# Rebalancing the attention normalisation, the rotary embedding and the per-head key scaling across Vector, Scalar and GpSimd

A Trainium2 kernel in Tile, reviewed for correctness before it was run.

## The reference

~~~python
import jax, jax.numpy as jnp
from jax import lax
import numpy as np
D_MODEL = 1024
BATCH = 1
SEQ = 512
DEPTH = 4
CHUNK = 64
QBLOCK = 128
ROPE_THETA = 10000.0
EPS = 1e-6
N_MIXERS = 3
N_A = (DEPTH + 2) // 3
N_B = (DEPTH + 1) // 3
N_C = DEPTH // 3
A_WIDTH = D_MODEL
CONV_WIDTH = 3
B_HEADS = 16
B_HEAD_DIM = 64
B_WIDTH = B_HEADS * B_HEAD_DIM
IDX_HEADS = 8
IDX_DIM = 64
IDX_ROPE_DIM = 32
TOPK_MAX = 256
B_IN_COLS = 4 * B_WIDTH + IDX_HEADS * IDX_DIM + IDX_DIM + IDX_HEADS
C_HEADS = 16
C_Q_LORA = 384
C_KV_LORA = 256
C_NOPE = 64
C_ROPE = 32
C_V = 64
C_QK = C_NOPE + C_ROPE
C_WIDTH = C_HEADS * C_V
C_IN_COLS = C_Q_LORA + C_KV_LORA + C_ROPE + C_WIDTH
kernel_name = "hybrid_conv_dsa_mla_stream_encoder"
def rmsnorm(x, g):
    xf = x.astype(jnp.float32)
    y = xf * lax.rsqrt(jnp.mean(xf * xf, axis=-1, keepdims=True) + EPS)
    return (y * g.astype(jnp.float32)).astype(x.dtype)
def rope(x, pos):
    d = x.shape[-1]
    half = d // 2
    inv = ROPE_THETA ** (-jnp.arange(half, dtype=jnp.float32) / half)
    ang = pos.astype(jnp.float32)[..., None] * inv
    cos = jnp.cos(ang)[:, :, None, :]
    sin = jnp.sin(ang)[:, :, None, :]
    xf = x.astype(jnp.float32)
    x1, x2 = xf[..., :half], xf[..., half:]
    out = jnp.concatenate([x1 * cos - x2 * sin, x2 * cos + x1 * sin], axis=-1)
    return out.astype(x.dtype)
def chunk_visible(q_pos, k_pos):
    return (k_pos // CHUNK)[None, :] <= (q_pos // CHUNK)[:, None]
def short_conv_mixer(xn, w_in, conv_w, conv_b, w_out):
    bg, cg, hv, z = jnp.split(xn @ w_in, 4, axis=-1)
    u = cg * hv
    y = lax.conv_general_dilated(
        u, conv_w[:, None, :].astype(u.dtype), window_strides=(1,),
        padding=[(CONV_WIDTH - 1, 0)], dimension_numbers=("NWC", "WIO", "NWC"),
        feature_group_count=A_WIDTH) + conv_b
    return (bg * y * jax.nn.silu(z)) @ w_out
def dsa_mixer(xn, positions, w_in, q_norm, k_norm, w_out):
    bsz, seq, _ = xn.shape
    cuts = np.cumsum([B_WIDTH, B_WIDTH, B_WIDTH, B_WIDTH, IDX_HEADS * IDX_DIM, IDX_DIM]).tolist()
    q, k, v, z, qi, ki, wi = jnp.split(xn @ w_in, cuts, axis=-1)
    q = rope(rmsnorm(q.reshape(bsz, seq, B_HEADS, B_HEAD_DIM), q_norm), positions)
    k = rope(rmsnorm(k.reshape(bsz, seq, B_HEADS, B_HEAD_DIM), k_norm), positions)
    v = v.reshape(bsz, seq, B_HEADS, B_HEAD_DIM)
    qi = qi.reshape(bsz, seq, IDX_HEADS, IDX_DIM)
    qi = jnp.concatenate([rope(qi[..., :IDX_ROPE_DIM], positions), qi[..., IDX_ROPE_DIM:]], axis=-1)
    ki = ki[:, :, None, :]
    ki = jnp.concatenate([rope(ki[..., :IDX_ROPE_DIM], positions), ki[..., IDX_ROPE_DIM:]], axis=-1)[:, :, 0, :]
    wi = wi * (IDX_HEADS ** -0.5 * IDX_DIM ** -0.5)
    topk = min(TOPK_MAX, seq // 4)
    nb = seq // QBLOCK
    scale = B_HEAD_DIM ** -0.5
    def blocks(t):
        return t.reshape((bsz * nb, QBLOCK) + t.shape[2:])
    bidx = jnp.repeat(jnp.arange(bsz, dtype=jnp.int32), nb)
    qstart = jnp.tile(jnp.arange(nb, dtype=jnp.int32) * QBLOCK, bsz)
    k_pos = jnp.arange(seq, dtype=jnp.int32)
    def attend(args):
        q_b, qi_b, w_b, b, q0 = args
        k_b, v_b, ki_b = k[b], v[b], ki[b]
        rel = jax.nn.relu(jnp.einsum("qhd,sd->qhs", qi_b, ki_b).astype(jnp.float32))
        score = jnp.einsum("qh,qhs->qs", w_b.astype(jnp.float32), rel)
        q_pos = q0 + jnp.arange(QBLOCK, dtype=jnp.int32)
        score = jnp.where(chunk_visible(q_pos, k_pos), score, -jnp.inf)
        top_val, top_idx = lax.top_k(score, topk)
        valid = jnp.isfinite(top_val)
        k_sel = k_b[top_idx]
        v_sel = v_b[top_idx]
        logits = jnp.einsum("qhd,qkhd->qhk", q_b, k_sel).astype(jnp.float32) * scale
        logits = jnp.where(valid[:, None, :], logits, -jnp.inf)
        p = jax.nn.softmax(logits, axis=-1).astype(v_sel.dtype)
        return jnp.einsum("qhk,qkhd->qhd", p, v_sel)
    o = lax.map(attend, (blocks(q), blocks(qi), blocks(wi), bidx, qstart))
    o = o.reshape(bsz, seq, B_WIDTH)
    return (o * jax.nn.silu(z)) @ w_out
def dense_chunk_attention(q, k, v, scale):
    bsz, seq, heads, dqk = q.shape
    nb = seq // QBLOCK
    qb = q.reshape(bsz, nb, QBLOCK, heads, dqk).transpose(1, 0, 2, 3, 4)
    starts = jnp.arange(nb, dtype=jnp.int32) * QBLOCK
    k_pos = jnp.arange(seq, dtype=jnp.int32)
    def attend(args):
        q_b, q0 = args
        logits = jnp.einsum("bqhd,bshd->bhqs", q_b, k).astype(jnp.float32) * scale
        mask = chunk_visible(q0 + jnp.arange(QBLOCK, dtype=jnp.int32), k_pos)
        logits = jnp.where(mask[None, None], logits, -jnp.inf)
        p = jax.nn.softmax(logits, axis=-1).astype(v.dtype)
        return jnp.einsum("bhqs,bshd->bqhd", p, v)
    o = lax.map(attend, (qb, starts))
    return o.transpose(1, 0, 2, 3, 4).reshape(bsz, seq, heads, v.shape[-1])
def mla_mixer(xn, positions, w_in, q_lat_norm, kv_lat_norm, w_uq, w_ukv, q_norm, k_norm, w_out):
    bsz, seq, _ = xn.shape
    cuts = np.cumsum([C_Q_LORA, C_KV_LORA, C_ROPE]).tolist()
    cq, ckv, kr, z = jnp.split(xn @ w_in, cuts, axis=-1)
    q = (rmsnorm(cq, q_lat_norm) @ w_uq).reshape(bsz, seq, C_HEADS, C_QK)
    kv = (rmsnorm(ckv, kv_lat_norm) @ w_ukv).reshape(bsz, seq, C_HEADS, C_NOPE + C_V)
    k_nope, v = kv[..., :C_NOPE], kv[..., C_NOPE:]
    k = jnp.concatenate([k_nope, jnp.broadcast_to(kr[:, :, None, :], (bsz, seq, C_HEADS, C_ROPE))], axis=-1)
    q = rmsnorm(q, q_norm)
    k = rmsnorm(k, k_norm)
    q = jnp.concatenate([q[..., :C_NOPE], rope(q[..., C_NOPE:], positions)], axis=-1)
    k = jnp.concatenate([k[..., :C_NOPE], rope(k[..., C_NOPE:], positions)], axis=-1)
    o = dense_chunk_attention(q, k, v, C_QK ** -0.5).reshape(bsz, seq, C_WIDTH)
    return (o * jax.nn.silu(z)) @ w_out
def setup_inputs(seed: int = 0) -> dict:
    key = jax.random.key(seed)
    ks = iter(jax.random.split(key, 32))
    f32 = jnp.float32
    def dense(shape, fan_in):
        return jax.random.normal(next(ks), shape, f32) * fan_in ** -0.5
    def gain(shape):
        return 1.0 + 0.02 * jax.random.normal(next(ks), shape, f32)
    x = jax.random.normal(next(ks), (BATCH, SEQ, D_MODEL), f32)
    offset = jax.random.randint(next(ks), (BATCH,), 0, 64, dtype=jnp.int32) * CHUNK
    positions = offset[:, None] + jnp.arange(SEQ, dtype=jnp.int32)[None, :]
    return {
        "x": x,
        "positions": positions,
        "a_norm": gain((N_A, D_MODEL)),
        "a_w_in": dense((N_A, D_MODEL, 4 * A_WIDTH), D_MODEL),
        "a_conv_w": dense((N_A, CONV_WIDTH, A_WIDTH), CONV_WIDTH),
        "a_conv_b": 0.02 * jax.random.normal(next(ks), (N_A, A_WIDTH), f32),
        "a_w_out": dense((N_A, A_WIDTH, D_MODEL), A_WIDTH),
        "b_norm": gain((N_B, D_MODEL)),
        "b_w_in": dense((N_B, D_MODEL, B_IN_COLS), D_MODEL),
        "b_q_norm": gain((N_B, B_HEAD_DIM)),
        "b_k_norm": gain((N_B, B_HEAD_DIM)),
        "b_w_out": dense((N_B, B_WIDTH, D_MODEL), B_WIDTH),
        "c_norm": gain((N_C, D_MODEL)),
        "c_w_in": dense((N_C, D_MODEL, C_IN_COLS), D_MODEL),
        "c_q_lat_norm": gain((N_C, C_Q_LORA)),
        "c_kv_lat_norm": gain((N_C, C_KV_LORA)),
        "c_w_uq": dense((N_C, C_Q_LORA, C_HEADS * C_QK), C_Q_LORA),
        "c_w_ukv": dense((N_C, C_KV_LORA, C_HEADS * (C_NOPE + C_V)), C_KV_LORA),
        "c_q_norm": gain((N_C, C_QK)),
        "c_k_norm": gain((N_C, C_QK)),
        "c_w_out": dense((N_C, C_WIDTH, D_MODEL), C_WIDTH),
    }
def reference(x, positions, a_norm, a_w_in, a_conv_w, a_conv_b, a_w_out,
              b_norm, b_w_in, b_q_norm, b_k_norm, b_w_out,
              c_norm, c_w_in, c_q_lat_norm, c_kv_lat_norm, c_w_uq, c_w_ukv, c_q_norm, c_k_norm, c_w_out):
    for i in range(DEPTH):
        kind, j = i % N_MIXERS, i // N_MIXERS
        if kind == 0:
            y = short_conv_mixer(rmsnorm(x, a_norm[j]), a_w_in[j], a_conv_w[j], a_conv_b[j], a_w_out[j])
        elif kind == 1:
            y = dsa_mixer(rmsnorm(x, b_norm[j]), positions, b_w_in[j], b_q_norm[j], b_k_norm[j], b_w_out[j])
        else:
            y = mla_mixer(rmsnorm(x, c_norm[j]), positions, c_w_in[j], c_q_lat_norm[j], c_kv_lat_norm[j],
                          c_w_uq[j], c_w_ukv[j], c_q_norm[j], c_k_norm[j], c_w_out[j])
        x = x + y
    return x
_drawn_inputs = setup_inputs
def setup_inputs(seed=0):
    import zlib
    import numpy as np
    out = dict(_drawn_inputs(seed))
    spreads = {}
    factors = {'a_conv_b': 2.956,
     'b_norm': 4.54,
     'b_q_norm': 8.0,
     'b_k_norm': 8.0,
     'c_norm': 8.0,
     'c_q_lat_norm': 8.0,
     'c_kv_lat_norm': 8.0,
     'c_q_norm': 8.0,
     'c_k_norm': 8.0}
    for name, (base, spread) in spreads.items():
        noise = np.random.default_rng([zlib.crc32(name.encode()), seed]).standard_normal(out[name].shape)
        drawn = base * np.exp(spread * noise) if base else spread * noise
        out[name] = __import__('jax').numpy.asarray(drawn.astype(out[name].dtype))
    for name, factor in factors.items():
        out[name] = (out[name] * factor).astype(out[name].dtype)
    return out
~~~

## The kernel before

This version passed the check below.

Parts that the change does not touch are left out, as marked.

~~~python
import math
from contextlib import ExitStack
import numpy as np
import concourse.bass as bass
import concourse.tile as tile
from concourse import mybir
from concourse._compat import with_exitstack
F32 = mybir.dt.float32
F32R = mybir.dt.float32r
I32 = mybir.dt.int32
AF = mybir.ActivationFunctionType
OP = mybir.AluOpType
AX = mybir.AxisListType
P = 128
S = 512
D = 1024
NK = D // P
NT = S // P
EPS = 1e-6
TOPK = 128
NEG = -1.0e30
GONE = -3.0e38
B_SCALE = 64 ** -0.5
C_SCALE = 96 ** -0.5
W_SCALE = 8 ** -0.5 * 64 ** -0.5
INV = [1.0, 0.7498942017555237, 0.5623413324356079, 0.4216965138912201, 0.3162277638912201,
# ... lines 27 to 33 left out
TWO_PI = 2.0 * math.pi
# ... lines 35 to 43 left out
BIG_PARTS = _parts(TWO_PI * 65536, 11, 3)
PI_PARTS = _parts(TWO_PI, 8, 5)
MAGIC = 12582912.0
# ... lines 47 to 51 left out
def encoder(ctx: ExitStack, tc: tile.TileContext, a, out, depth=4):
    nc = tc.nc
    sb = ctx.enter_context(tc.tile_pool(name="sb", bufs=1))
    ps = ctx.enter_context(tc.tile_pool(name="ps", bufs=3, space=bass.MemoryType.PSUM))
    act_e, dve, pool, pe = nc.scalar, nc.vector, nc.gpsimd, nc.tensor
    def const(shape, name, dtype=F32):
        return sb.tile(shape, dtype, name=name, bufs=1)
    BUFS = {"gt": 2, "rp": 5, "T": 18, "v": 4, "gate": 10, "p": 6, "pt": 4, "qk": 4, "xh": NK, "xl": NK,
            "raw": 3, "whi": 4, "wlo": 4}
    BANKS = {"pj": 2, "pt": 2, "o": 1, "tr": 1}
    def tile_of(tag, name, shape=(P, S), dtype=F32):
        return sb.tile(list(shape), dtype, name=name, tag=tag, bufs=BUFS[tag])
    def wk(name, shape=(P, S), dtype=F32):
        return tile_of("rp", name, shape, dtype)
    def tiny(name, n, dtype=F32, tag="tiny"):
        return sb.tile([P, n], dtype, name=name, tag=tag, bufs=24)
    def bank(name, tag):
        return ps.tile([P, S], F32, name=name, tag=tag, bufs=BANKS[tag])
    def two_banks(name):
        b = ps.tile([P, 2, S], F32, name=name, tag="s", bufs=1)
        return [b[:, 0], b[:, 1]]
    def banks_of(name, which):
        if which % 2 == 0:
            return [bank(name, "pj") for _ in range(2)] + two_banks(name)
# ... lines 76 to 127 left out
    X = [sb.tile([P, S], F32, name=f"x{k}", tag="x", bufs=NK) for k in range(NK)]
# ... lines 129 to 156 left out
    GN = {}
# ... lines 158 to 162 left out
    RW = {}
# ... lines 164 to 202 left out
    pool.memset(minus_half, -0.5)
    def small_rsqrt(v, n, scale, out=None):
        m = tiny("mean", n)
        pool.tensor_scalar(m, v, scale, EPS, op0=OP.mult, op1=OP.add)
# ... lines 207 to 209 left out
    def products(o, l, r, first, last):
# ... lines 211 to 213 left out
        clock[0] += 0.00125 * max(256, o.shape[1])
    def side_by_side(outs, ls, rs):
        for i, (x, y) in enumerate(((0, 0), (0, 1), (1, 0))):
            for o, l, r in zip(outs, ls, rs):
# ... lines 218 to 256 left out
    class Split:
        def __init__(self, gain):
            self.gain, self.act = gain, []
        def __call__(self, k):
            while len(self.act) <= k:
                self.more()
            return self.act[k]
        def more(self):
            k = len(self.act)
            hi = tile_of("xh", "xh", dtype=F32R)
            lo = tile_of("xl", "xl", dtype=F32R)
            g = self.gain[:, k:k + 1]
            act_e.activation(hi, X[k], AF.Copy, scale=g)
            dve.scalar_tensor_tensor(lo, X[k], g, hi.bitcast(F32), op0=OP.mult, op1=OP.subtract)
            self.act.append((hi, lo))
        def sums(self):
            acc = None
            for k in range(NK):
                sq = wk("sq")
                act_e.activation(sq, X[k], AF.Square)
                if acc is not None:
                    new = wk("acc")
                    e = dve if k >= NK - 2 else pool
                    e.tensor_tensor(out=new, in0=acc, in1=sq, op=OP.add)
                    sq = new
                acc = sq
            return acc
    def token_sums(acc):
        p = bank("sums", "tr")
        for t in range(NT):
            nc.tensor.matmul(p[:, t:t + 1], acc[:, t * P:(t + 1) * P], ones[:, 0:1], start=True, stop=True)
        clock[0] += 1.5
        return p
    def rstd(act):
        p = token_sums(act.sums())
        v = tiny("var", NT)
        dve.tensor_copy(v, p[:, :NT])
        r = sb.tile([P, NT], F32, name="rtok", tag="rtok", bufs=2)
# ... lines 295 to 301 left out
        R = sb.tile([P, S], F32, name="R", tag="R", bufs=1)
        q = bank("rb", "tr")
        for i in range(2):
            pe.matmul(q, ones_r, d[i], start=i == 0, stop=i == 1)
        clock[0] += 0.45
        act_e.activation(R, q, AF.Copy)
        return r, R
    def wide_rstd(act):
        q = bank("rb", "tr")
        x = act.sums()
        hi, lo = wk("sh", dtype=F32R), wk("sl", dtype=F32R)
        act_e.activation(hi, x, AF.Copy)
        dve.tensor_tensor(lo, x, hi.bitcast(F32), op=OP.subtract)
        for i, y in enumerate((hi, lo)):
            pe.matmul(q, ones_r, y, start=i == 0, stop=i == 1)
        clock[0] += 0.45
        v = wk("var")
        dve.tensor_scalar(v, q, 1.0 / D, EPS, op0=OP.mult, op1=OP.add)
        R = sb.tile([P, S], F32, name="R", tag="R", bufs=1)
        rsqrt(v, lambda name, dtype=F32: wk(name, dtype=dtype), R)
        return R
    def half_silu(z, R, out_):
        zr = tile_of("gt", "zr")
        dve.scalar_tensor_tensor(zr, z, 0.5, R, op0=OP.mult, op1=OP.mult)
        th = tile_of("gt", "th")
        act_e.activation(th, zr, AF.Tanh)
        dve.scalar_tensor_tensor(out_, th, 1.0, zr, op0=OP.add, op1=OP.mult)
    def residual(f, b, last):
        if last:
            o = wk("out")
            dve.tensor_tensor(o, b, X[f], op=OP.add)
            nc.sync.dma_start(out[:, f, :], o)
        else:
            dve.tensor_tensor(X[f], b, X[f], op=OP.add)
    def project_out(groups, act, last=False):
        f = 0
        for i, g in enumerate(groups):
            nb = g.n // P
            banks = banks_of("po", i + 1) if nb == 4 else [bank("po", ["pj", "pt"][i % 2])]
            run(features(g, act, lambda j, b, f=f: residual(f + j, b, last), banks))
            f += nb
    def layer_a(j, last):
# ... lines 344 to 346 left out
        G = []
        def mixer(f, banks):
            if f == 0:
                st["R2"] = tile_of("v", "R2")
                pool.tensor_tensor(out=st["R2"], in0=st["R"], in1=st["R"], op=OP.mult)
            R, R2 = st["R"], st["R2"]
            bg, cg, hv, z = banks
# ... lines 354 to 357 left out
            y = tile_of("gate", "y")
            act_e.activation(y, u, AF.Identity, scale=taps[:, 16 + f:17 + f], bias=cb[:, f:f + 1])
            s = tile_of("gate", "s")
            half_silu(z, R, s)
            dve.scalar_tensor_tensor(y[:, 1:], u[:, :S - 1], taps[:, 8 + f:9 + f], y[:, 1:],
                                           op0=OP.mult, op1=OP.add)
            dve.scalar_tensor_tensor(y[:, 2:], u[:, :S - 2], taps[:, f:f + 1], y[:, 2:],
                                           op0=OP.mult, op1=OP.add)
            b2 = tile_of("gate", "b2")
            dve.tensor_tensor(b2, bg, R, op=OP.mult)
            m = tile_of("gate", "m")
            pool.tensor_tensor(out=m, in0=b2, in1=s, op=OP.mult)
            g = tile_of("gate", "ga")
            dve.tensor_tensor(g, m, y, op=OP.mult)
            hi = tile_of("T", "ghi", dtype=F32R)
            lo = tile_of("T", "glo", dtype=F32R)
            act_e.activation(hi, g, AF.Copy)
            dve.tensor_tensor(out=lo, in0=g, in1=hi.bitcast(F32), op=OP.subtract)
            G.append((hi, lo))
        for f in range(8):
            banks = banks_of("pa", f)
            for i, _ in enumerate(features(a[f"a_in{j}"][f], act, lambda i, b: None, banks)):
                if f == 0 and i == 5:
# ... lines 381 to 387 left out
    def angles():
# ... lines 389 to 393 left out
        for period, parts in ((TWO_PI * 65536, BIG_PARTS), (TWO_PI, PI_PARTS)):
            n = tile_of("T", "turns", (P, NT, 32))
            dve.tensor_scalar(n, r, 1.0 / period, MAGIC, op0=OP.mult, op1=OP.add)
            dve.tensor_scalar(n, n, MAGIC, None, op0=OP.subtract)
            for c in parts:
                q = tile_of("T", "ang", (P, NT, 32))
                dve.scalar_tensor_tensor(q, n, -c, r, op0=OP.mult, op1=OP.add)
                r = q
        w = tile_of("T", "wrap", (P, NT, 32))
        dve.tensor_scalar(w, r, math.pi * (1 - 1e-7), -math.pi * (1 - 1e-7), op0=OP.min, op1=OP.max)
        sn = const([P, NT, 32], "sin")
        act_e.activation(sn, w, AF.Sin)
        m = tile_of("T", "mag", (P, NT, 32))
        dve.scalar_tensor_tensor(m, w, -1.0, w, op0=OP.mult, op1=OP.max)
        h = tile_of("T", "quarter", (P, NT, 32))
        dve.tensor_scalar(h, m, -1.0, math.pi / 2, op0=OP.mult, op1=OP.add)
        cs = const([P, NT, 32], "cos")
        act_e.activation(cs, h, AF.Sin)
        return sn, cs
    def rope_table(sn, cs, half, g, name):
        step = 32 // half
        if name is None:
            both = sb.tile([P, 2, NT, 2, half], F32, name="table", tag="table", bufs=2)
        else:
            both = const([P, 2, NT, 2, half], name)
        C, T = both[:, 0], both[:, 1]
        for i in range(2):
            sgn = -1.0 if i == 0 else 1.0
            if g is None:
                dve.tensor_copy(C[:, :, i], cs[:, :, ::step])
                dve.tensor_scalar(T[:, :, i], sn[:, :, ::step], sgn, None, op0=OP.mult)
            else:
                mine = g[:, None, half * i:half * (i + 1)].to_broadcast([P, NT, half])
                other = g[:, None, half * (1 - i):half * (2 - i)].to_broadcast([P, NT, half])
                dve.tensor_tensor(C[:, :, i], cs[:, :, ::step], mine, op=OP.mult)
                dve.scalar_tensor_tensor(T[:, :, i], sn[:, :, ::step], sgn, other, op0=OP.mult, op1=OP.mult)
        return C, T
    def rotate(o, x, C, T):
        A, B, half = x.shape[1], x.shape[2], x.shape[4]
        pa = tile_of("rp", "ropea", (P, A, B, 2 * half))
        xf = x.rearrange("p a b i j -> p a b (i j)")
        pool.tensor_tensor(out=pa, in0=xf, in1=C.rearrange("p a i j -> p a (i j)")[:, :, None]
                                .to_broadcast([P, A, B, 2 * half]), op=OP.mult)
        pb = tile_of("rp", "ropeb", (P, A, B, 2, half))
        for i in range(2):
            dve.tensor_tensor(pb[:, :, :, i], x[:, :, :, 1 - i],
                                    T[:, :, None, i].to_broadcast([P, A, B, half]), op=OP.mult)
        dve.tensor_tensor(o.rearrange("p a b i j -> p a b (i j)"), pa,
                                pb.rearrange("p a b i j -> p a b (i j)"), op=OP.add)
    turns, early_turns = [0], [True]
    def to_features(dst, src, n):
        turns[0] += 1
        p = bank("tr", "o" if early_turns[0] and turns[0] % 2 else "tr")
        for t in range(NT):
            pe.transpose(p[:n, t * P:(t + 1) * P], src(t), ident)
        clock[0] += 0.45
        if isinstance(dst, list):
            act_e.activation(dst[0], p, AF.Copy)
            dve.tensor_tensor(dst[1], p, dst[0].bitcast(F32), op=OP.subtract)
        else:
            copy(dst[:n], p[:n])
    class Filler:
        def __init__(self, parts):
            self.parts, self.done, self.at = parts, 0.0, 0
        def step(self):
            while self.at < len(self.parts):
                before = clock[0]
                try:
                    next(self.parts[self.at])
                except StopIteration:
                    self.at += 1
                    continue
                self.done += clock[0] - before
                return True
            return False
        def to(self, cost):
            while self.done < cost and self.step():
                pass
        def through(self, part):
            while self.at <= part and self.step():
                pass
    def attention(jobs, filler):
        early_turns[0] = False
        chunks = []
        for j in jobs:
            mine = [(j, e, ts) for ts in ([0, 1], [2], [3]) for e in range(2)]
            for i, c in enumerate(mine):
                chunks.append(c + (j["fill"][0] + (j["fill"][1] - j["fill"][0]) * (i + 1) / len(mine),))
        stage, soft, wide, outs = {}, {}, {}, {}
        def parts(ts):
            o = 0
            for t in ts:
                yield t, slice(o, o + (t + 1) * P)
                o += (t + 1) * P
        def scores(c):
            j, _, ts = chunks[c][:3]
            if ts[0] == 0:
                filler.through(j["after"])
            banks = two_banks("s")
            n = len(ts)
            for t, w in parts(ts):
                j["scores"]([b[:, w] for b in banks], t)
            ps_ = [tile_of("p", "p") for _ in range(2)]
            mn = [tiny("mn", n, tag="small") for _ in range(2)]
            sm = [tiny("sum", n, tag="small") for _ in range(2)]
            for e in range(2):
                p = ps_[e]
                for i, (t, w) in enumerate(parts(ts)):
                    dve.tensor_tensor_reduce(out=p[:, w], in0=banks[e][:, w], in1=j["masks"](t), scale=j["qs"](e, t),
                                             scalar=-GONE, op0=OP.add, op1=OP.min, accum_out=mn[e][:, i:i + 1])
                for i, (t, w) in enumerate(parts(ts)):
                    act_e.activation(p[:, w], p[:, w], AF.Exp, bias=mn[e][:, i:i + 1], scale=-1.0,
                                     accum_out=sm[e][:, i:i + 1])
                stage[c + e] = p, sm[e]
        def normalise(c):
            ts = chunks[c][2]
            p, sm = stage.pop(c)
            rc = tiny("rc", len(ts), tag="small")
            dve.reciprocal(rc, sm)
            for i, (t, w) in enumerate(parts(ts)):
                dve.tensor_scalar(p[:, w], p[:, w], rc[:, i:i + 1], None, op0=OP.mult)
            soft[c] = p
        def turn(c):
            j, e, ts = chunks[c][:3]
            p = soft.pop(c)
            b = bank("pt", "pt")
            n = sum(t + 1 for t in ts) * P
            for i in range(0, n, P):
                pe.transpose(b[:, i:i + P], p[:, i:i + P], ident)
                clock[0] += 0.11
            x = tile_of("pt", "pt")
            if c % 6 == 5:
                dve.tensor_copy(x[:, :n], b[:, :n])
            else:
                act_e.activation(x[:, :n], b[:, :n], AF.Copy)
            wide[c] = x
        def mix(c):
            j, e, ts = chunks[c][:3]
            if e == 0:
                return
            if ts[0] == 0:
                outs[id(j)] = bank("o", "o")
            o = outs[id(j)]
            x = [wide.pop(c - 1), wide.pop(c)]
            for t, w in parts(ts):
                for kb in range(t + 1):
                    i = w.start + kb * P
                    for e in range(2):
                        pe.matmul(o[64 * e:64 * e + 64, t * P:(t + 1) * P], j["v"](e, kb), x[e][:, i:i + P],
                                  start=t == 0, stop=t == NT - 1 and kb == t)
                        clock[0] += 0.134
            if ts[-1] == NT - 1:
                if j["gate"]:
                    dve.tensor_tensor(j["dst"](), o, j["dst"](), op=OP.mult)
                else:
                    dve.tensor_copy(j["dst"](), o)
        N = len(chunks)
        ahead = 4
        for c in range(-ahead, N + 1):
# ... lines 553 to 560 left out
            if c + ahead < N:
                filler.to(chunks[c + ahead][3])
        while filler.step():
            pass
        early_turns[0] = True
    def gate_steps(groups, R, store, tag="pj"):
        for g in groups:
            def finish(i, b):
                store.append(tile_of("gate", "gate"))
                half_silu(b, R, store[-1])
            yield from features(g, st_act[0], finish, [bank("pz", tag)])
    st_act = [None]
    def branch_out(groups, G, last):
        act = []
        for x in G:
            hi = tile_of("xh", "xh", dtype=F32R)
            lo = tile_of("xl", "xl", dtype=F32R)
            act_e.activation(hi, x, AF.Copy)
            dve.tensor_tensor(lo, x, hi.bitcast(F32), op=OP.subtract)
            act.append((hi, lo))
        project_out(groups, lambda k: act[k], last)
    def layer_b(last):
# ... lines 583 to 585 left out
        ti = rope_table(sn, cs, 16, None, "ti")
        tq = rope_table(sn, cs, 32, RW["bq"], None)
        tk = rope_table(sn, cs, 32, RW["bk"], None)
        idx = [tile_of("v", "idx", (P, 512)) for _ in range(NT)]
        key = [sb.tile([P, P], F32, name="key", tag="key", bufs=4) for _ in range(NT)]
        wi = const([P, NT, 8], "wi")
        def fin_a(t, b):
            act_e.activation(idx[t][:, :320], b[:, :320], AF.Copy, scale=st["r"][:, t:t + 1])
        def fin_b(t, b):
            r = st["r"][:, t:t + 1]
            act_e.activation(idx[t][:, 320:], b[:, :192], AF.Copy, scale=r)
            dve.tensor_scalar(key[t][:, :64], b[:, 192:256], r, None, op0=OP.mult)
            dve.tensor_scalar(wi[:, t], b[:, 256:264], r, W_SCALE, op0=OP.mult, op1=OP.mult)
            C, T = (x[:, t:t + 1] for x in ti)
            for x, heads in ((idx[t], 8), (key[t], 1)):
                w = x.rearrange("p (h d) -> p h d", d=64)[:, :heads, :32].rearrange(
                    "p (a h) (i j) -> p a h i j", a=1, i=2)
                rotate(w, w, C, T)
            dve.tensor_copy(key[t][:, 64:], key[t][:, :64])
        gen = tokens(a["b_idx"][0], act, fin_a, banks_of("pi", 0))
# ... lines 606 to 616 left out
        def select():
            for t in range(1, NT):
                n = (t + 1) * P
                sc = None
                for pair in range(4):
# ... lines 622 to 625 left out
                    for e, b in enumerate(banks):
                        rel = tile_of("p", "rel")
                        act_e.activation(rel[:, :n], b[:, :n], AF.Relu)
                        w = wi[:, t, 2 * pair + e:2 * pair + e + 1]
                        if sc is None:
                            sc = tile_of("pt", "score")
                            dve.tensor_scalar(sc[:, :n], rel[:, :n], w, 0.0, op0=OP.mult, op1=OP.add)
                        else:
                            dve.scalar_tensor_tensor(sc[:, :n], rel[:, :n], w, sc[:, :n], op0=OP.mult, op1=OP.add)
                    yield
                dve.memset(sc[0:64, n - 64:n], NEG)
                for r in range(TOPK // 8):
                    m8 = tiny("m8", 8)
                    dve.max(m8, sc[:, :n])
                    dve.match_replace(out=sc[:, :n], in_to_replace=m8, in_values=sc[:, :n], imm_value=GONE)
# ... lines 641 to 643 left out
                                        op0=OP.is_gt, op1=OP.mult)
        def masks(t):
            return mask[t] if t else cmask[:, S - P:]
        def token_factors():
            for name, k in (("r2", None), ("rs", -B_SCALE)):
                st[name] = const([P, NT], "b" + name)
                if k is None:
                    pool.tensor_tensor(out=st[name], in0=st["r"], in1=st["r"], op=OP.mult)
                else:
                    pool.tensor_scalar(st[name], st["r"], k, 0.0, op0=OP.mult, op1=OP.add)
        def query_key(group, which, scales, dst, banks):
            raw = []
            sums = tiny("hs", 16)
            def fin(i, b):
                x = tile_of("qk", "qk", (P, 2, 256))
                act_e.activation(x.rearrange("p t c -> p (t c)"), b, AF.Copy)
                q = tile_of("rp", "qk2", (P, 2, 256))
                act_e.activation(q.rearrange("p t c -> p (t c)"), b, AF.Square)
                dve.tensor_reduce(sums[:, 8 * i:8 * i + 8], q.rearrange("p t (h d) -> p (t h) d", d=64),
                                        axis=AX.X, op=OP.add)
                raw.append(x)
            yield from tokens(group, act, fin, banks)
            v = tiny("hv", 16)
            pool.tensor_tensor(out=by_head(v), in0=by_head(sums), in1=st["r2"][:, :, None].to_broadcast([P, NT, 4]),
                               op=OP.mult)
            y = small_rsqrt(v, 16, 1.0 / 64)
            if which == "q":
                pool.tensor_tensor(out=scales, in0=by_head(y), in1=st["rs"][:, :, None].to_broadcast([P, NT, 4]),
                                   op=OP.mult)
            else:
                f = tiny("hf", 16)
                pool.tensor_tensor(out=by_head(f), in0=by_head(y), in1=st["r"][:, :, None].to_broadcast([P, NT, 4]),
                                   op=OP.mult)
            for i, x in enumerate(raw):
                if which == "k":
                    x3 = x.rearrange("p t (h d) -> p (t h) d", d=64)
                    dve.tensor_tensor(x3, x3, f[:, 8 * i:8 * i + 8, None].to_broadcast([P, 8, 64]), op=OP.mult)
                x5 = x.rearrange("p t (h i j) -> p t h i j", h=4, i=2)
                C, T = (tab[:, 2 * i:2 * i + 2] for tab in (tq if which == "q" else tk))
                rotate(x5, x5, C, T)
            for p in range(2):
                to_features(dst[p], lambda t: raw[t // 2][:, t % 2, p * P:(p + 1) * P], P)
        def values(group, dst, banks):
            def fin(i, b):
                for j in range(2):
                    t = 2 * i + j
                    act_e.activation(dst[i][:, j], b[:, j * 256:(j + 1) * 256], AF.Copy, scale=st["r"][:, t:t + 1])
            yield from tokens(group, act, fin, banks)
        sets = {}
        def project(g, tags):
            s = sets[g] = dict(qs=sb.tile([P, NT, 4], F32, name="qs", tag="qs", bufs=2))
            for n, w in enumerate("qkv"):
                banks = [bank("p" + w, tags[n % len(tags)]) for _ in range(2)]
                group = a["b_" + w][g]
                if w == "v":
                    s[w] = [tile_of("v", "v", (P, 2, 256)) for _ in range(2)]
                    yield from values(group, s["v"], banks)
                else:
                    s[w] = [[tile_of("T", w + "T", dtype=F32R) for _ in range(2)] for _ in range(2)]
                    yield from query_key(group, w, s["qs"], s[w], banks)
        def job(pair, after, fill):
            g, i = divmod(pair, 2)
            def scores(outs, t):
                ws = [slice(64 * e, 64 * e + 64) for e in range(2)]
                side_by_side(outs, [[x[w, t * P:(t + 1) * P] for x in sets[g]["q"][i]] for w in ws],
                             [[x[w, :(t + 1) * P] for x in sets[g]["k"][i]] for w in ws])
            return dict(scores=scores, masks=masks, after=after, fill=fill, gate=pair < 6,
                        v=lambda e, t: sets[g]["v"][t // 2][:, t % 2, (2 * i + e) * 64:(2 * i + e) * 64 + 64],
                        qs=lambda e, t: sets[g]["qs"][:, t, 2 * i + e:2 * i + e + 1],
                        dst=lambda: gate[pair] if pair < 6 else plain[pair - 6])
        gate, plain = [], []
        token_factors()
# ... lines 716 to 725 left out
        for p in range(2):
            pool.tensor_tensor(out=plain[p], in0=plain[p], in1=gate[6 + p], op=OP.mult)
        branch_out(a["b_out"], gate[:6] + plain, last)
    def layer_c(last):
        act = st_act[0] = Split(GN["c0"])
        sn, cs = TAB["sc"]
        tq = rope_table(sn, cs, 16, RW["cq"][:, 64:], "ti")
        tk = rope_table(sn, cs, 16, RW["ck"][:, 64:], "uck")
        gqk = const([P, 64], "gqk")
        dve.tensor_tensor(gqk, RW["cq"][:, :64], RW["ck"][:, :64], op=OP.mult)
        lat = {"q": [], "kv": []}
        sums = {"q": None, "kv": None}
        kr = wk("kr", (32, S))
        def latent(which, gain, b):
            i = len(lat[which])
            g = GN[gain][:, i:i + 1]
            hi = tile_of("T", "lhi", dtype=F32R)
            lo = tile_of("T", "llo", dtype=F32R)
            act_e.activation(hi, b, AF.Copy, scale=g)
            dve.scalar_tensor_tensor(lo, b, g, hi.bitcast(F32), op0=OP.mult, op1=OP.subtract)
            lat[which].append((hi, lo))
            sq = wk("sq")
            act_e.activation(sq, b, AF.Square)
            if sums[which] is not None:
                new = wk("acc")
                pool.tensor_tensor(out=new, in0=sums[which], in1=sq, op=OP.add)
                sq = new
            sums[which] = sq
        def finish_1(i, b):
            if i < 2:
                latent("kv", "kvlat", b)
            else:
                latent("q", "qlat", b)
        def finish_2(i, b):
            if i == 0:
                latent("q", "qlat", b)
            else:
                act_e.activation(kr, b[:32], AF.Copy)
        gate = []
        for i, _ in enumerate(features(a["c_lat"][0], act, finish_1, banks_of("pl", 0))):
# ... lines 766 to 768 left out
        run(gate_steps(a["c_z"][:2], R, gate))
        def factor(which, n):
            p = token_sums(sums[which])
            v = tiny("lv", NT)
            r2 = tiny("lr2", NT)
            pool.tensor_tensor(out=r2, in0=r, in1=r, op=OP.mult)
            dve.tensor_tensor(v, p[:, :NT], r2, op=OP.mult)
            y = small_rsqrt(v, NT, 1.0 / n)
            f = const([P, NT], "f" + which)
            pool.tensor_tensor(out=f, in0=y, in1=r, op=OP.mult)
            return f
        fkv = factor("kv", 256)
        fq = factor("q", 384)
        p = bank("kr", "tr")
        for t in range(NT):
            nc.tensor.transpose(p[:, 32 * t:32 * t + 32], kr[:, t * P:(t + 1) * P], ident[:32, :32])
        krt = wk("krt", (P, NT, 32))
        dve.tensor_tensor(krt, p[:, :P].rearrange("p (t d) -> p t d", d=32),
                                r[:, :, None].to_broadcast([P, NT, 32]), op=OP.mult)
        sq = wk("krq", (P, NT, 32))
        dve.tensor_tensor(sq, krt, krt, op=OP.mult)
        krs = const([P, NT], "krs")
        dve.tensor_reduce(krs, sq, axis=AX.X, op=OP.add)
        krr = const([P, NT, 32], "krr")
        rotate(krr.rearrange("p t (b i j) -> p t b i j", b=1, i=2),
               krt.rearrange("p t (b i j) -> p t b i j", b=1, i=2), *tk)
        fq2 = const([P, NT], "fq2")
        pool.tensor_tensor(out=fq2, in0=fq, in1=fq, op=OP.mult)
        fqs = const([P, NT], "fqs")
        pool.tensor_scalar(fqs, fq, -C_SCALE, 0.0, op0=OP.mult, op1=OP.add)
        def queries(g, qs, dst):
            raw = [None] * NT
            sums = tiny("hs", 16)
            def fin(t, b):
                x = raw[t] = tile_of("qk", "qk", (P, 384))
                act_e.activation(x, b[:, :384], AF.Copy)
                q = tile_of("rp", "qk2", (P, 384))
                pool.tensor_tensor(out=q, in0=x, in1=x, op=OP.mult)
                dve.tensor_reduce(sums[:, 4 * t:4 * t + 4], q.rearrange("p (h d) -> p h d", d=96),
                                        axis=AX.X, op=OP.add)
                x = x.rearrange("p (h d) -> p h d", d=96)
                dve.tensor_tensor(x[:, :, :64], x[:, :, :64], gqk[:, None].to_broadcast([P, 4, 64]), op=OP.mult)
                x5 = x[:, :, 64:].rearrange("p (a h) (i j) -> p a h i j", a=1, i=2)
                rotate(x5, x5, *(tab[:, t:t + 1] for tab in tq))
            yield from tokens_short(a["c_uq"][g], lat["q"], fin, "pj")
            v = tiny("hv", 16)
            pool.tensor_tensor(out=by_head(v), in0=by_head(sums), in1=fq2[:, :, None].to_broadcast([P, NT, 4]),
                               op=OP.mult)
            y = small_rsqrt(v, 16, 1.0 / 96)
            pool.tensor_tensor(out=qs, in0=by_head(y), in1=fqs[:, :, None].to_broadcast([P, NT, 4]), op=OP.mult)
            def finish(h):
                to_features(dst[h], lambda t: raw[t][:, h * 96:(h + 1) * 96], 96)
            for h in range(4):
                finish(h)
        def keys_values(g, dst, vals):
            sums = tiny("hs", 16)
            ks = [tile_of("gate", "kk", (P, 4, 96)) for _ in range(NT)]
            def fin(t, b):
                b3 = b.rearrange("p (h d) -> p h d", d=P)
                x3 = ks[t][:, :, :64]
                act_e.activation(x3, b3[:, :, :64], AF.Copy, scale=fkv[:, t:t + 1])
                act_e.activation(vals[t // 2][:, t % 2], b3[:, :, 64:], AF.Copy, scale=fkv[:, t:t + 1])
                q = tile_of("rp", "qk2", (P, 4, 64))
                pool.tensor_tensor(out=q, in0=x3, in1=x3, op=OP.mult)
                dve.tensor_reduce(sums[:, 4 * t:4 * t + 4], q, axis=AX.X, op=OP.add)
            yield from tokens_short(a["c_ukv"][g], lat["kv"], fin, "pj")
            v = tiny("hv", 16)
            pool.tensor_tensor(out=by_head(v), in0=by_head(sums), in1=krs[:, :, None].to_broadcast([P, NT, 4]),
                               op=OP.add)
            y = small_rsqrt(v, 16, 1.0 / 96)
            for t in range(NT):
                x = ks[t]
                yt = y[:, 4 * t:4 * t + 4, None]
                dve.tensor_tensor(x[:, :, :64], x[:, :, :64], yt.to_broadcast([P, 4, 64]), op=OP.mult)
                dve.tensor_tensor(x[:, :, 64:], krr[:, t, None].to_broadcast([P, 4, 32]),
                                        yt.to_broadcast([P, 4, 32]), op=OP.mult)
            def finish(h):
                to_features(dst[h], lambda t: ks[t][:, h], 96)
            for h in range(4):
                finish(h)
        def masks(t):
            return cmask[:, S - (t + 1) * P:]
        sets = {}
        def project(g):
            s = sets[g] = dict(q=[tile_of("T", "qT") for _ in range(4)], k=[tile_of("T", "kT") for _ in range(4)],
                               v=[tile_of("v", "v", (P, 2, 4, 64)) for _ in range(2)],
                               qs=sb.tile([P, NT, 4], F32, name="qs", tag="qs", bufs=2))
            yield from keys_values(g, s["k"], s["v"])
            yield from queries(g, s["qs"], s["q"])
        def job(pair, after, fill):
            g, i = divmod(pair, 2)
            def scores(outs, t):
                for e, o in enumerate(outs):
                    pe.matmul(o, sets[g]["q"][2 * i + e][:96, t * P:(t + 1) * P],
                              sets[g]["k"][2 * i + e][:96, :(t + 1) * P], start=True, stop=True)
                clock[0] += (t + 1) * P / 300
            return dict(scores=scores, masks=masks, after=after, fill=fill, gate=pair < 6,
                        v=lambda e, t: sets[g]["v"][t // 2][:, t % 2, 2 * i + e],
                        qs=lambda e, t: sets[g]["qs"][:, t, 2 * i + e:2 * i + e + 1],
                        dst=lambda: gate[pair] if pair < 6 else plain[pair - 6])
        plain = [tile_of("gate", "plain") for _ in range(2)]
        z = a["c_z"]
# ... lines 871 to 875 left out
        for p in range(2):
            pool.tensor_tensor(out=plain[p], in0=plain[p], in1=gate[6 + p], op=OP.mult)
        branch_out(a["c_out"], gate[:6] + plain, last)
    TAB = {}
    for i in range(depth):
# ... lines 881 to 883 left out
        elif kind == 1:
# ... lines 885 to 889 left out
            enter(a["b_z"][6:] + a["b_out"])
        else:
            z = a["c_z"]
            enter(a["c_lat"] + z[:2])
# ... lines 894 to 899 left out
    for i in range(depth):
# ... lines 901 to 903 left out
        elif kind == 1:
            layer_b(i == depth - 1)
        else:
            layer_c(i == depth - 1)
def _rows(w, cols):
# ... lines 909 to 912 left out
def pack(inputs):
# ... lines 914 to 926 left out
    def put(name, w, cols):
        arr[name] = _rows(w, cols)
        return name
    def outs(name, w, last=False):
        g = [put(f"{name}_0", w, slice(0, 512))]
        if last:
            return g + [put(f"{name}_1{j}", w, slice(512 + P * j, 640 + P * j)) for j in range(4)]
        return g + [put(f"{name}_1", w, slice(512, 1024))]
    for j in range(2):
        w = f["a_w_in"][j]
        groups[f"a_in{j}"] = [
            put(f"a_in{j}_{i}", w, np.concatenate([np.arange(P) + D * b + P * i for b in range(4)]))
            for i in range(8)]
        groups[f"a_out{j}"] = outs(f"a_out{j}", f["a_w_out"][j], last=j == 1)
    w = f["b_w_in"][0]
    for n, c in (("q", 0), ("k", 1024), ("v", 2048)):
# ... lines 943 to 951 left out
    groups["c_ukv"] = [put(f"c_ukv_{i}", f["c_w_ukv"][0], slice(512 * i, 512 * i + 512)) for i in range(4)]
    groups["c_out"] = outs("c_out", f["c_w_out"][0])
    groups["b_out"] = outs("b_out", f["b_w_out"][0])
    return arr, groups
def build(nc, arr, groups, depth=4):
    a = {k: nc.dram_tensor("in_" + k, v.shape, mybir.dt.from_np(v.dtype), kind="ExternalInput").ap()
# ... lines 958 to 963 left out
    out = nc.dram_tensor("out", [P, NK, S], F32, kind="ExternalOutput").ap()
# ... lines 965 to 976 left out
~~~

## The change

The change takes load off the Vector engine in the two attention layers. Rotary embedding of queries and keys moves into the projection's finish step: the swapped-half product is read straight from the PSUM bank, and GpSimd does the final add. The per-head key factor is applied after the rotation, also on GpSimd. In attention, the row sums of a head pair share one tile, so one reciprocal serves both heads; GpSimd then scales the even head and ScalarE the odd one.

~~~diff
--- before.py
+++ after.py
@@ -427,20 +427,21 @@
                 other = g[:, None, half * (1 - i):half * (2 - i)].to_broadcast([P, NT, half])
                 dve.tensor_tensor(C[:, :, i], cs[:, :, ::step], mine, op=OP.mult)
                 dve.scalar_tensor_tensor(T[:, :, i], sn[:, :, ::step], sgn, other, op0=OP.mult, op1=OP.mult)
         return C, T
-    def rotate(o, x, C, T):
+    def rotate(o, x, C, T, bank=None):
         A, B, half = x.shape[1], x.shape[2], x.shape[4]
         pa = tile_of("rp", "ropea", (P, A, B, 2 * half))
         xf = x.rearrange("p a b i j -> p a b (i j)")
         pool.tensor_tensor(out=pa, in0=xf, in1=C.rearrange("p a i j -> p a (i j)")[:, :, None]
                                 .to_broadcast([P, A, B, 2 * half]), op=OP.mult)
         pb = tile_of("rp", "ropeb", (P, A, B, 2, half))
         for i in range(2):
-            dve.tensor_tensor(pb[:, :, :, i], x[:, :, :, 1 - i],
+            dve.tensor_tensor(pb[:, :, :, i], (x if bank is None else bank)[:, :, :, 1 - i],
                                     T[:, :, None, i].to_broadcast([P, A, B, half]), op=OP.mult)
-        dve.tensor_tensor(o.rearrange("p a b i j -> p a b (i j)"), pa,
-                                pb.rearrange("p a b i j -> p a b (i j)"), op=OP.add)
+        e = dve if bank is None else pool
+        e.tensor_tensor(out=o.rearrange("p a b i j -> p a b (i j)"), in0=pa,
+                        in1=pb.rearrange("p a b i j -> p a b (i j)"), op=OP.add)
     turns, early_turns = [0], [True]
     def to_features(dst, src, n):
         turns[0] += 1
         p = bank("tr", "o" if early_turns[0] and turns[0] % 2 else "tr")
@@ -478,9 +479,9 @@
         for j in jobs:
             mine = [(j, e, ts) for ts in ([0, 1], [2], [3]) for e in range(2)]
             for i, c in enumerate(mine):
                 chunks.append(c + (j["fill"][0] + (j["fill"][1] - j["fill"][0]) * (i + 1) / len(mine),))
-        stage, soft, wide, outs = {}, {}, {}, {}
+        stage, soft, wide, outs, factors = {}, {}, {}, {}, {}
         def parts(ts):
             o = 0
             for t in ts:
                 yield t, slice(o, o + (t + 1) * P)
@@ -494,25 +495,31 @@
             for t, w in parts(ts):
                 j["scores"]([b[:, w] for b in banks], t)
             ps_ = [tile_of("p", "p") for _ in range(2)]
             mn = [tiny("mn", n, tag="small") for _ in range(2)]
-            sm = [tiny("sum", n, tag="small") for _ in range(2)]
+            sm = tiny("sum", 2 * n, tag="small")
             for e in range(2):
                 p = ps_[e]
                 for i, (t, w) in enumerate(parts(ts)):
                     dve.tensor_tensor_reduce(out=p[:, w], in0=banks[e][:, w], in1=j["masks"](t), scale=j["qs"](e, t),
                                              scalar=-GONE, op0=OP.add, op1=OP.min, accum_out=mn[e][:, i:i + 1])
                 for i, (t, w) in enumerate(parts(ts)):
                     act_e.activation(p[:, w], p[:, w], AF.Exp, bias=mn[e][:, i:i + 1], scale=-1.0,
-                                     accum_out=sm[e][:, i:i + 1])
-                stage[c + e] = p, sm[e]
+                                     accum_out=sm[:, e * n + i:e * n + i + 1])
+                stage[c + e] = p, sm
         def normalise(c):
-            ts = chunks[c][2]
+            e, ts = chunks[c][1:3]
             p, sm = stage.pop(c)
-            rc = tiny("rc", len(ts), tag="small")
-            dve.reciprocal(rc, sm)
+            if e == 0:
+                rc = tiny("rc", 2 * len(ts), tag="small")
+                dve.reciprocal(rc, sm)
+                factors[c] = factors[c + 1] = rc
+            rc = factors.pop(c)[:, e * len(ts):(e + 1) * len(ts)]
             for i, (t, w) in enumerate(parts(ts)):
-                dve.tensor_scalar(p[:, w], p[:, w], rc[:, i:i + 1], None, op0=OP.mult)
+                if e == 0:
+                    pool.tensor_scalar(p[:, w], p[:, w], rc[:, i:i + 1], None, op0=OP.mult)
+                else:
+                    act_e.activation(p[:, w], p[:, w], AF.Copy, scale=rc[:, i:i + 1])
             soft[c] = p
         def turn(c):
             j, e, ts = chunks[c][:3]
             p = soft.pop(c)
@@ -661,8 +668,12 @@
                 act_e.activation(q.rearrange("p t c -> p (t c)"), b, AF.Square)
                 dve.tensor_reduce(sums[:, 8 * i:8 * i + 8], q.rearrange("p t (h d) -> p (t h) d", d=64),
                                         axis=AX.X, op=OP.add)
                 raw.append(x)
+                x5, b5 = (y.rearrange("p t (h i j) -> p t h i j", h=4, i=2)
+                          for y in (x, b.rearrange("p (t c) -> p t c", c=256)))
+                C, T = (tab[:, 2 * i:2 * i + 2] for tab in (tq if which == "q" else tk))
+                rotate(x5, x5, C, T, b5)
             yield from tokens(group, act, fin, banks)
             v = tiny("hv", 16)
             pool.tensor_tensor(out=by_head(v), in0=by_head(sums), in1=st["r2"][:, :, None].to_broadcast([P, NT, 4]),
                                op=OP.mult)
@@ -676,12 +687,10 @@
                                    op=OP.mult)
             for i, x in enumerate(raw):
                 if which == "k":
                     x3 = x.rearrange("p t (h d) -> p (t h) d", d=64)
-                    dve.tensor_tensor(x3, x3, f[:, 8 * i:8 * i + 8, None].to_broadcast([P, 8, 64]), op=OP.mult)
-                x5 = x.rearrange("p t (h i j) -> p t h i j", h=4, i=2)
-                C, T = (tab[:, 2 * i:2 * i + 2] for tab in (tq if which == "q" else tk))
-                rotate(x5, x5, C, T)
+                    pool.tensor_tensor(out=x3, in0=x3, in1=f[:, 8 * i:8 * i + 8, None].to_broadcast([P, 8, 64]),
+                                       op=OP.mult)
             for p in range(2):
                 to_features(dst[p], lambda t: raw[t // 2][:, t % 2, p * P:(p + 1) * P], P)
         def values(group, dst, banks):
             def fin(i, b):
@@ -800,17 +809,17 @@
             raw = [None] * NT
             sums = tiny("hs", 16)
             def fin(t, b):
                 x = raw[t] = tile_of("qk", "qk", (P, 384))
-                act_e.activation(x, b[:, :384], AF.Copy)
                 q = tile_of("rp", "qk2", (P, 384))
-                pool.tensor_tensor(out=q, in0=x, in1=x, op=OP.mult)
+                act_e.activation(q, b[:, :384], AF.Square)
                 dve.tensor_reduce(sums[:, 4 * t:4 * t + 4], q.rearrange("p (h d) -> p h d", d=96),
                                         axis=AX.X, op=OP.add)
-                x = x.rearrange("p (h d) -> p h d", d=96)
-                dve.tensor_tensor(x[:, :, :64], x[:, :, :64], gqk[:, None].to_broadcast([P, 4, 64]), op=OP.mult)
-                x5 = x[:, :, 64:].rearrange("p (a h) (i j) -> p a h i j", a=1, i=2)
-                rotate(x5, x5, *(tab[:, t:t + 1] for tab in tq))
+                x, b = (y.rearrange("p (h d) -> p h d", d=96) for y in (x, b[:, :384]))
+                act_e.activation(x[:, :, 64:], b[:, :, 64:], AF.Copy)
+                dve.tensor_tensor(x[:, :, :64], b[:, :, :64], gqk[:, None].to_broadcast([P, 4, 64]), op=OP.mult)
+                x5, b5 = (y[:, :, 64:].rearrange("p (a h) (i j) -> p a h i j", a=1, i=2) for y in (x, b))
+                rotate(x5, x5, *(tab[:, t:t + 1] for tab in tq), b5)
             yield from tokens_short(a["c_uq"][g], lat["q"], fin, "pj")
             v = tiny("hv", 16)
             pool.tensor_tensor(out=by_head(v), in0=by_head(sums), in1=fq2[:, :, None].to_broadcast([P, NT, 4]),
                                op=OP.mult)
@@ -838,11 +847,11 @@
             y = small_rsqrt(v, 16, 1.0 / 96)
             for t in range(NT):
                 x = ks[t]
                 yt = y[:, 4 * t:4 * t + 4, None]
-                dve.tensor_tensor(x[:, :, :64], x[:, :, :64], yt.to_broadcast([P, 4, 64]), op=OP.mult)
-                dve.tensor_tensor(x[:, :, 64:], krr[:, t, None].to_broadcast([P, 4, 32]),
-                                        yt.to_broadcast([P, 4, 32]), op=OP.mult)
+                pool.tensor_tensor(out=x[:, :, :64], in0=x[:, :, :64], in1=yt.to_broadcast([P, 4, 64]), op=OP.mult)
+                pool.tensor_tensor(out=x[:, :, 64:], in0=krr[:, t, None].to_broadcast([P, 4, 32]),
+                                   in1=yt.to_broadcast([P, 4, 32]), op=OP.mult)
             def finish(h):
                 to_features(dst[h], lambda t: ks[t][:, h], 96)
             for h in range(4):
                 finish(h)
~~~

## The check

The check is the build for the chip, then a run in the instruction-level simulator with its race detector on. The run must end, and the outputs must be finite and agree with the reference within bounds. The ways it can end:

A. it passes
B. a data race: two accesses to the same memory (SBUF, PSUM or DRAM) that nothing orders, a PSUM bank conflict among them
C. a semaphore race: a wait that different increments can meet, or an increment or clear that is not ordered with a wait and can change what the wait sees
D. deadlock or hang: instructions wait on each other for ever, whether the build finds the cycle, the simulator stops, or the run times out
E. NaN or inf turns up in an output or on the way
F. wrong values: finite, but they differ from the reference by more than the check allows
G. a read of memory that was never written or still holds another tile's data, or an access out of bounds
H. the build refuses the kernel: no space, an operand or instruction that the hardware rules do not allow, or a check of the builder such as low-precision accumulation
I. the chip stops the program with an error

## The review, before the run

**GpSimd and PSUM.** The PSUM page of the Trainium skill says GpSimd can never touch PSUM, so every moved operand matters.
- With `bank` given, `rotate` has GpSimd compute `pa` from `xf`, a view of the SBUF tile `x`. It then adds `pa` and `pb` into `o`, which is also `x`.
- Only `dve.tensor_tensor(pb[:, :, :, i], (x if bank is None else bank)...)` reads the bank. Its other input is the SBUF table, so there is a single PSUM input.
- In `queries`, `b[:, :, :64]` is multiplied by `gqk` on Vector, again with one PSUM input.
- The moved key products use `x3`, `f`, `krr`, `yt` and `ks`, all in SBUF.

**Bank lifetime and conflicts.** ScalarE (`Copy`, `Square`) and Vector now read the same bank without a data edge between all of those reads. Tile orders accesses to one bank, and the old `latent` already mixed ScalarE and Vector reads this way. The added reads stay inside `fin`, before the bank's next use in program order.

**In-place rotation.** `pa` reads `x` before GpSimd's add overwrites it, and `pb` no longer reads `x`. ScalarE writes the full `x` in `query_key` first. In `queries`, ScalarE writes columns 64: of each head and Vector writes :64, so all 384 columns exist before `to_features` reads `raw[t]`.

**Slots.**
- `rp` has 5 buffers. One finish step uses `qk2`, `ropea` and `ropeb`. `qk2` is dead after the reduce, and nothing from `rp` outlives the finish step.
- `qk` still holds 2 tiles in layer B and 4 in layer C, against 4 buffers.
- `small` has 24 buffers. A pair now takes two `mn`, one `sum` and one `rc`, where it took six tiles before. The largest tile grows from 2 to 4 floats, which is negligible space.
- `p`, `pt`, `gate` and `T` keep their lifetimes, so no cycle over slots appears.

**Shared sums.** `scores` fills both heads: `accum_out=sm[:, e * n + i:e * n + i + 1]`. For `ts=[0,1]`, n=2 and columns 0 to 3 are all written; for the single-tile chunks, columns 0 and 1 are. `stage[c + e]` is set for both heads before the even chunk is normalised, so `dve.reciprocal(rc, sm)` reads no unwritten column. `chunks` lists e=0 then e=1 for each `ts`, so `factors[c + 1]` exists when the odd chunk pops it. The slice `e * len(ts):(e + 1) * len(ts)` matches the layout.

**Shapes.**
- In layer B, `b` goes 512 → (2,256) → (2,4,2,32), which matches `x5` and the tables cut with `2 * i:2 * i + 2`.
- In layer C, `b[:, :384]` goes to (4,96), and its tail to (1,4,2,16), which matches `tab[:, t:t + 1]`.
- `raw[t]` is bound before `x` is renamed, so it stays the flat tile.
- The parameter `bank` hides the allocator only inside `rotate`, which does not call it.

**Numerics.** Rotation is linear over a head's 64 columns and `f` is one scalar per token and head, so scaling afterwards gives the same key up to fp32 rounding. The gains sit in the tables and are applied before mixing either way. `Square` replaces a product in layer C; the skill's "ScalarE: Activation LUTs" page gives it a budget of 1 ULP. The selection path (`idx`, `key`, `select`) takes the unchanged branch of `rotate`, so top-k membership does not move.

**Races.** All accesses go through tracked tiles. Consecutive GpSimd operations work on the same partitions, so the cross-core hazard on the skill's GPSIMD page does not arise.

**Least trusted place.** `pool.tensor_scalar(p[:, w], p[:, w], rc[:, i:i + 1], None, op0=OP.mult)`. The visible GpSimd calls of this kind all use two immediates and two operations, often with a dummy add of 0.0. This one takes a per-partition pointer and no second operation. Vector uses exactly this form, and no page forbids it on GpSimd, but no visible line proves the builder accepts it. The ScalarE counterpart, `AF.Copy` with a `[P, 1]` scale, is already used in `fin_a`.

Chances: A 0.83, B 0.02, C 0.01, D 0.03, E 0.01, F 0.03, G 0.01, H 0.05, I 0.01.

Forecast: A

## The result

The version passed the check. It also gave the right result on a Trainium2 chip.

## Which parts matter

Each of these was run through the same check:

- the change without its part at lines 506 to 665 (from `accum_out=sm[e][:, i:i + 1])`) of the kernel before: was refused by the build ("IndexError: too many indices for AP: access pattern is 1-dimensional, but 2 were indexed /   line 904, in encoder: layer_b(i == depth - 1) /   line 723, in layer_b: attention([job(p, p // 2 - 2, ends[p:p + 2]) for p in range(8)],")

## Why

The version passed the check and was right on a chip. The places below are where it could have broken.

**Row sums shared by a head pair.** `sm = tiny("sum", 2 * n, tag="small")` is now one tile, and head `e` writes `accum_out=sm[:, e * n + i:e * n + i + 1]`.
- For `ts=[0, 1]`, n is 2, so head 0 fills columns 0 and 1 and head 1 fills columns 2 and 3. For `[2]` and `[3]`, each head fills one of two columns.
- `scores` stores both stages before either is normalised. `dve.reciprocal(rc, sm)` therefore depends on every `Exp` of the pair and reads no unwritten column.
- The read side `[:, e * len(ts):(e + 1) * len(ts)]` uses the same layout. Without the `e * n` offset, head 1 would overwrite head 0's sums and leave columns unwritten (not run).

The run with a part left out shows this coupling. It kept the wide `sm` but restored `sm[e][:, i:i + 1]`, along with the old `normalise` and layer B's finish step without the rotation. `sm` was then a tile and no longer a list, so `sm[e]` dropped a dimension, and the build refused it with "too many indices for AP". The allocation and its indexing must change together. That run stopped at the build, so it tests nothing about the rotation or the engine moves.

**Order of the pair.** `factors[c] = factors[c + 1] = rc` is set at the even chunk and popped at both. If the odd chunk were normalised first, the pop would find no key while the kernel is being traced. The build succeeded, so that order holds, although the driving loop is left out above.

**GpSimd and PSUM.** GpSimd has no path to PSUM. In `rotate` it computes `pa` from `x` and adds `pa` and `pb`, all in SBUF. Only `dve.tensor_tensor(pb[:, :, :, i], (x if bank is None else bank)...)` reads the bank. In `queries`, `act_e.activation(x[:, :, 64:], b[:, :, 64:], AF.Copy)` exists so that `pa` has an SBUF source. Without it, GpSimd would read columns that were never written (not run).

**Reads of one bank by two engines.** ScalarE (`Copy`, `Square`) and Vector (`pb`, and the `gqk` product) read the same projection bank. The printed lines write no semaphores; the ordering comes from the framework's bank tracking. The earlier `latent` already mixed ScalarE and Vector reads of one bank.

**Rotation in place.** In the calls that pass a bank, `o` and `x` are the same view of one tile. The add depends on `pa` and `pb`, and `pa` is the last reader of the old `x`. `pb` comes from the bank, which still holds the unrotated values.

**Key factor after rotation.** `f` holds one value per token and head. Rotation is linear within a head, so the two commute up to rounding. In layer B the sums still come from a `Square` of the bank, before gains and rotation. In layer C the `Square` also reads the bank, before `gqk` is applied. Squaring the rotated `x` would have put the gains into the norm (not run).

**Pointer scalar on GpSimd.** `pool.tensor_scalar(p[:, w], p[:, w], rc[:, i:i + 1], None, op0=OP.mult)` was accepted and gave right values.

**Not settled.** No run isolates the rotation, the layer C changes or the GpSimd key products. The size of the numerical margin and any gain in speed are not shown.

## On a chip

The reported chip run gave the right result, so for that run the correctness question a simulator pass leaves open is answered. Whether the rebalancing saves time on the chip is open, because no timing is shown. This rests on the reported result alone.

## The review in hindsight

The forecast was right. The deciding step was following each operand moved to GpSimd back to its memory: `xf`, `pa`, `pb`, `x3`, `f`, `krr`, `yt` and `ks` are all in SBUF, and of the engines that read the bank there is only Vector and ScalarE. The review did not trace `p` and `rc` by name; both are SBUF tiles too. Counting the columns of `sm` for n=2 and n=1 closed the other main risk.

The least trusted place, the pointer-scalar `pool.tensor_scalar` with no second operation, was left as a doubt. The build accepted it and the values were right.

One step was thinner than it read: "so `factors[c + 1]` exists when the odd chunk pops it" follows from the order of `chunks` only if the loop normalises the even chunk of each pair before the odd one. That loop is left out above, so the review should have marked this as an assumption. A wrong order would have shown as a missing key during tracing.

## What to carry to other kernels

When work moves to GpSimd, trace each operand to its memory: anything in PSUM needs an SBUF copy or must stay with Vector or ScalarE. When several small tiles are merged into one, change the allocation, the writer's index and the reader's slice together; here the wide tile with the old `sm[e]` index was refused by the build. When a scale moves across a linear step, check that it is constant over the span being mixed and that its statistic is still taken from the original values.
